# Kernel tail: the last residual block, its sum of squares, the final norm and the output stores of the second token tile, cut into finer pieces

A Trainium2 kernel in raw Bass, reviewed for correctness before it was run.

## The reference

~~~python
import math
import jax, jax.numpy as jnp
from jax import lax
import numpy as np
D_MODEL = 2048
BATCH = 1
SEQ = 256
DEPTH = 2
N_EVEN = (DEPTH + 1) // 2
N_ODD = DEPTH // 2
HEAD_DIM = 128
FOX_HEADS = (D_MODEL // 2) // HEAD_DIM
RET_HEADS = (D_MODEL // 2) // HEAD_DIM
FOX_WIDTH = FOX_HEADS * HEAD_DIM
RET_WIDTH = RET_HEADS * HEAD_DIM
Q_BLOCK = 128
RET_CHUNK = 128
S5_WIDTH = D_MODEL // 2
S5_GROUP = 16
S5_GROUPS = S5_WIDTH // S5_GROUP
S5_STATE = 64
CONV_WIDTH = D_MODEL // 2
CONV_K = 3
MEM_LEN = 256
XA_HEADS = 4
XA_HEAD_DIM = 128
XA_WIDTH = XA_HEADS * XA_HEAD_DIM
D_FF = 4 * D_MODEL
EVEN_IN = 3 * FOX_WIDTH + FOX_HEADS + 4 * RET_WIDTH
ODD_IN = S5_WIDTH + 3 * CONV_WIDTH
MIX_OUT = FOX_WIDTH + RET_WIDTH
EPS = 1e-6
ROPE_BASE = 10000.0
kernel_name = 'hybrid_fox_retnet_s5_shortconv_trunk'
F32 = jnp.float32
def rmsnorm(x, g):
    xf = x.astype(F32)
    y = xf * lax.rsqrt(jnp.mean(xf * xf, axis=-1, keepdims=True) + EPS)
    return (y * g.astype(F32)).astype(x.dtype)
def to_heads(t, n_heads):
    b, l, _ = t.shape
    return t.reshape(b, l, n_heads, -1).transpose(0, 2, 1, 3)
def fox_attention(q, k, v, f_logit):
    b, h, l, d = q.shape
    nq = l // Q_BLOCK
    c = jnp.cumsum(jax.nn.log_sigmoid(f_logit.astype(F32)), axis=1).transpose(0, 2, 1)
    qb = q.reshape(b, h, nq, Q_BLOCK, d).transpose(2, 0, 1, 3, 4)
    cb = c.reshape(b, h, nq, Q_BLOCK).transpose(2, 0, 1, 3)
    kpos = jnp.arange(l)
    scale = d ** -0.5
    def block(args):
        qi, ci, i = args
        s = jnp.einsum('bhqd,bhkd->bhqk', qi, k, preferred_element_type=F32) * scale
        s = s + ci[..., None] - c[:, :, None, :]
        qpos = i * Q_BLOCK + jnp.arange(Q_BLOCK)
        s = jnp.where(qpos[:, None] >= kpos[None, :], s, -jnp.inf)
        p = jax.nn.softmax(s, axis=-1)
        return jnp.einsum('bhqk,bhkd->bhqd', p.astype(v.dtype), v)
    o = lax.map(block, (qb, cb, jnp.arange(nq)))
    return o.transpose(1, 0, 3, 2, 4).reshape(b, l, h * d)
def rotary(t):
    d = t.shape[-1]
    l = t.shape[2]
    half = d // 2
    inv = ROPE_BASE ** (-jnp.arange(half, dtype=F32) / half)
    ang = jnp.arange(l, dtype=F32)[:, None] * inv[None, :]
    cos, sin = jnp.cos(ang), jnp.sin(ang)
    t1 = t[..., :half].astype(F32)
    t2 = t[..., half:].astype(F32)
    return jnp.concatenate([t1 * cos - t2 * sin, t1 * sin + t2 * cos], axis=-1).astype(t.dtype)
def retention(q, k, v):
    b, h, l, d = q.shape
    cs = RET_CHUNK
    n = l // cs
    q = rotary(q)
    k = rotary(k) * (d ** -0.5)
    log_g = jnp.log1p(-jnp.exp2(-5.0 - jnp.arange(h, dtype=F32)))
    pos = jnp.arange(cs, dtype=F32)
    diff = pos[:, None] - pos[None, :]
    dmask = jnp.where(diff >= 0, jnp.exp(log_g[:, None, None] * jnp.maximum(diff, 0.0)), 0.0)
    zeta = jnp.exp(log_g[:, None] * (cs - 1 - pos)[None, :])
    xi = jnp.exp(log_g[:, None] * (pos + 1)[None, :])
    g_chunk = jnp.exp(log_g * cs)
    qc = q.reshape(b, h, n, cs, d)
    kc = k.reshape(b, h, n, cs, d)
    vc = v.reshape(b, h, n, cs, d)
    s = jnp.einsum('bhnid,bhnjd->bhnij', qc, kc, preferred_element_type=F32) * dmask[None, :, None]
    o_intra = jnp.einsum('bhnij,bhnje->bhnie', s, vc.astype(F32))
    kv = jnp.einsum('bhnjd,hj,bhnje->nbhde', kc.astype(F32), zeta, vc.astype(F32))
    def step(r, kv_n):
        return g_chunk[None, :, None, None] * r + kv_n, r
    _, r_prev = lax.scan(step, jnp.zeros_like(kv[0]), kv)
    o_cross = jnp.einsum('bhnid,nbhde->bhnie', qc.astype(F32), r_prev) * xi[None, :, None, :, None]
    o = (o_intra + o_cross).reshape(b, h, l, d)
    mu = jnp.mean(o, axis=-1, keepdims=True)
    var = jnp.mean(jnp.square(o - mu), axis=-1, keepdims=True)
    o = (o - mu) * lax.rsqrt(var + EPS)
    return o.transpose(0, 2, 1, 3).reshape(b, l, h * d)
def s5_mixer(u, a_re, a_im, b_re, b_im, c_re, c_im, d_skip, log_step, w_glu):
    bsz, l, _ = u.shape
    uf = u.astype(F32).reshape(bsz, l, S5_GROUPS, S5_GROUP)
    lam = lax.complex(jnp.minimum(a_re.astype(F32), -1e-4), a_im.astype(F32))
    step = jnp.exp(log_step.astype(F32))
    a_bar = jnp.exp(lam * step)
    b_bar = ((a_bar - 1.0) / lam)[..., None] * lax.complex(b_re.astype(F32), b_im.astype(F32))
    bu = jnp.einsum('blgc,gpc->blgp', uf.astype(jnp.complex64), b_bar)
    a_seq = jnp.broadcast_to(a_bar, (l,) + a_bar.shape)
    def combine(e1, e2):
        a1, b1 = e1
        a2, b2 = e2
        return a1 * a2, a2 * b1 + b2
    states = jax.vmap(lambda bu_b: lax.associative_scan(combine, (a_seq, bu_b), axis=0)[1])(bu)
    c_mat = lax.complex(c_re.astype(F32), c_im.astype(F32))
    y = jnp.einsum('blgp,gcp->blgc', states, c_mat).real + d_skip.astype(F32) * uf
    y = y.reshape(bsz, l, S5_WIDTH)
    g = jax.nn.gelu(y)
    return (g * jax.nn.sigmoid(g @ w_glu.astype(F32))).astype(u.dtype)
def short_conv_mixer(h, gate_b, gate_c, conv_w):
    z = gate_c * h
    rhs = conv_w[:, None, :].astype(z.dtype)
    y = lax.conv_general_dilated(z, rhs, window_strides=(1,), padding=[(CONV_K - 1, 0)],
                                 dimension_numbers=('NWC', 'WIO', 'NWC'),
                                 feature_group_count=z.shape[-1])
    return gate_b * y
def even_mixer(xn, w_in, b_forget, w_out):
    proj = xn @ w_in
    cuts = [FOX_WIDTH, 2 * FOX_WIDTH, 3 * FOX_WIDTH, 3 * FOX_WIDTH + FOX_HEADS,
            3 * FOX_WIDTH + FOX_HEADS + RET_WIDTH, 3 * FOX_WIDTH + FOX_HEADS + 2 * RET_WIDTH,
            3 * FOX_WIDTH + FOX_HEADS + 3 * RET_WIDTH]
    fq, fk, fv, ff, rq, rk, rv, rg = jnp.split(proj, cuts, axis=-1)
    fox = fox_attention(to_heads(fq, FOX_HEADS), to_heads(fk, FOX_HEADS), to_heads(fv, FOX_HEADS), ff + b_forget)
    ret = retention(to_heads(rq, RET_HEADS), to_heads(rk, RET_HEADS), to_heads(rv, RET_HEADS))
    ret = (jax.nn.silu(rg.astype(F32)) * ret).astype(xn.dtype)
    return jnp.concatenate([fox.astype(xn.dtype), ret], axis=-1) @ w_out
def odd_mixer(xn, w_in, a_re, a_im, b_re, b_im, c_re, c_im, d_skip, log_step, w_glu, conv_w, w_out):
    proj = xn @ w_in
    cuts = [S5_WIDTH, S5_WIDTH + CONV_WIDTH, S5_WIDTH + 2 * CONV_WIDTH]
    u, h, gb, gc = jnp.split(proj, cuts, axis=-1)
    ssm = s5_mixer(u, a_re, a_im, b_re, b_im, c_re, c_im, d_skip, log_step, w_glu)
    conv = short_conv_mixer(h, gb, gc, conv_w).astype(xn.dtype)
    return jnp.concatenate([ssm, conv], axis=-1) @ w_out
def cross_attention(xn, memn, wq, wkv, wo):
    b, l, _ = xn.shape
    m = memn.shape[1]
    q = (xn @ wq).reshape(b, l, XA_HEADS, XA_HEAD_DIM)
    k, v = jnp.split(memn @ wkv, 2, axis=-1)
    k = k.reshape(b, m, XA_HEADS, XA_HEAD_DIM)
    v = v.reshape(b, m, XA_HEADS, XA_HEAD_DIM)
    s = jnp.einsum('blhd,bmhd->bhlm', q, k, preferred_element_type=F32) * (XA_HEAD_DIM ** -0.5)
    p = jax.nn.softmax(s, axis=-1)
    o = jnp.einsum('bhlm,bmhd->blhd', p.astype(v.dtype), v).reshape(b, l, XA_WIDTH)
    return o @ wo
def sq_relu_mlp(xn, w1, w2):
    return jnp.square(jax.nn.relu(xn @ w1)) @ w2
def setup_inputs(seed: int = 0) -> dict:
    key = jax.random.key(seed)
    ks = jax.random.split(key, 32)
    def nrm(k, shape, scale):
        return jax.random.normal(k, shape, F32) * scale
    def gain(k, shape):
        return 1.0 + 0.05 * jax.random.normal(k, shape, F32)
    n_idx = jnp.arange(S5_STATE, dtype=F32)
    a_im0 = jnp.broadcast_to(math.pi * n_idx, (N_ODD, S5_GROUPS, S5_STATE))
    return {
        'x': nrm(ks[0], (BATCH, SEQ, D_MODEL), 1.0),
        'mem': nrm(ks[1], (BATCH, MEM_LEN, D_MODEL), 1.0),
        'norm_mix': gain(ks[2], (DEPTH, D_MODEL)),
        'norm_xattn': gain(ks[3], (DEPTH, D_MODEL)),
        'norm_mlp': gain(ks[4], (DEPTH, D_MODEL)),
        'norm_mem': gain(ks[5], (D_MODEL,)),
        'norm_final': gain(ks[6], (D_MODEL,)),
        'ab_w_in': nrm(ks[7], (N_EVEN, D_MODEL, EVEN_IN), D_MODEL ** -0.5),
        'ab_b_forget': 3.0 + 0.1 * jax.random.normal(ks[8], (N_EVEN, FOX_HEADS), F32),
        'ab_w_out': nrm(ks[9], (N_EVEN, MIX_OUT, D_MODEL), MIX_OUT ** -0.5),
        'cd_w_in': nrm(ks[10], (N_ODD, D_MODEL, ODD_IN), D_MODEL ** -0.5),
        's5_a_re': -0.5 + 0.01 * jax.random.normal(ks[11], (N_ODD, S5_GROUPS, S5_STATE), F32),
        's5_a_im': a_im0 + 0.01 * jax.random.normal(ks[12], (N_ODD, S5_GROUPS, S5_STATE), F32),
        's5_b_re': nrm(ks[13], (N_ODD, S5_GROUPS, S5_STATE, S5_GROUP), (2 * S5_GROUP) ** -0.5),
        's5_b_im': nrm(ks[14], (N_ODD, S5_GROUPS, S5_STATE, S5_GROUP), (2 * S5_GROUP) ** -0.5),
        's5_c_re': nrm(ks[15], (N_ODD, S5_GROUPS, S5_GROUP, S5_STATE), (2 * S5_STATE) ** -0.5),
        's5_c_im': nrm(ks[16], (N_ODD, S5_GROUPS, S5_GROUP, S5_STATE), (2 * S5_STATE) ** -0.5),
        's5_d': nrm(ks[17], (N_ODD, S5_GROUPS, S5_GROUP), 1.0),
        's5_log_step': jax.random.uniform(ks[18], (N_ODD, S5_GROUPS, S5_STATE), F32,
                                          minval=math.log(1e-3), maxval=math.log(1e-1)),
        's5_w_glu': nrm(ks[19], (N_ODD, S5_WIDTH, S5_WIDTH), S5_WIDTH ** -0.5),
        'conv_w': nrm(ks[20], (N_ODD, CONV_K, CONV_WIDTH), CONV_K ** -0.5),
        'cd_w_out': nrm(ks[21], (N_ODD, MIX_OUT, D_MODEL), MIX_OUT ** -0.5),
        'xa_wq': nrm(ks[22], (DEPTH, D_MODEL, XA_WIDTH), D_MODEL ** -0.5),
        'xa_wkv': nrm(ks[23], (DEPTH, D_MODEL, 2 * XA_WIDTH), D_MODEL ** -0.5),
        'xa_wo': nrm(ks[24], (DEPTH, XA_WIDTH, D_MODEL), XA_WIDTH ** -0.5),
        'mlp_w1': nrm(ks[25], (DEPTH, D_MODEL, D_FF), D_MODEL ** -0.5),
        'mlp_w2': nrm(ks[26], (DEPTH, D_FF, D_MODEL), D_FF ** -0.5),
    }
def reference(x, mem, norm_mix, norm_xattn, norm_mlp, norm_mem, norm_final,
              ab_w_in, ab_b_forget, ab_w_out, cd_w_in,
              s5_a_re, s5_a_im, s5_b_re, s5_b_im, s5_c_re, s5_c_im, s5_d, s5_log_step, s5_w_glu,
              conv_w, cd_w_out, xa_wq, xa_wkv, xa_wo, mlp_w1, mlp_w2):
    memn = rmsnorm(mem, norm_mem)
    h = x
    for layer in range(DEPTH):
        xn = rmsnorm(h, norm_mix[layer])
        if layer % 2 == 0:
            e = layer // 2
            mix = even_mixer(xn, ab_w_in[e], ab_b_forget[e], ab_w_out[e])
        else:
            o = layer // 2
            mix = odd_mixer(xn, cd_w_in[o], s5_a_re[o], s5_a_im[o], s5_b_re[o], s5_b_im[o],
                            s5_c_re[o], s5_c_im[o], s5_d[o], s5_log_step[o], s5_w_glu[o],
                            conv_w[o], cd_w_out[o])
        h = h + mix.astype(h.dtype)
        xa = cross_attention(rmsnorm(h, norm_xattn[layer]), memn, xa_wq[layer], xa_wkv[layer], xa_wo[layer])
        h = h + xa.astype(h.dtype)
        ff = sq_relu_mlp(rmsnorm(h, norm_mlp[layer]), mlp_w1[layer], mlp_w2[layer])
        h = h + ff.astype(h.dtype)
    return rmsnorm(h, norm_final)
_drawn_inputs = setup_inputs
def setup_inputs(seed=0):
    import zlib
    import numpy as np
    out = dict(_drawn_inputs(seed))
    spreads = {}
    factors = {'norm_xattn': 8.0,
     'norm_mem': 5.629,
     'ab_b_forget': 23.907,
     's5_a_re': 64.0,
     's5_a_im': 47.704,
     's5_b_re': 64.0,
     's5_b_im': 64.0,
     's5_c_re': 64.0,
     's5_c_im': 64.0,
     's5_log_step': 56.36}
    for name, (base, spread) in spreads.items():
        noise = np.random.default_rng([zlib.crc32(name.encode()), seed]).standard_normal(out[name].shape)
        drawn = base * np.exp(spread * noise) if base else spread * noise
        out[name] = __import__('jax').numpy.asarray(drawn.astype(out[name].dtype))
    for name, factor in factors.items():
        out[name] = (out[name] * factor).astype(out[name].dtype)
    return out
~~~

## The kernel before

This version passed the check below.

Parts that the change does not touch are left out, as marked.

~~~python
from contextlib import ExitStack
import concourse.bass as bass
import numpy as np
from concourse import mybir
F32 = mybir.dt.float32
F32R = mybir.dt.float32r
BF16 = mybir.dt.bfloat16
I32 = mybir.dt.int32
ACT = mybir.ActivationFunctionType
ALU = mybir.AluOpType
AX = mybir.AxisListType
P = 128
D = 2048
L = 256
TOK = L // P
NB = 512
BLOCKS = D // NB
FF = 4 * D
EPS = 1e-6
HD = 128
HALVES = 8
RING = 4
CHUNK = 1024
CHUNKS = FF // CHUNK
G, GC, ST = 64, 16, 64
Q = G // 2
T8 = 8
J = L // T8
GW = T8 * GC
NEG = -1.0e30
MIX, XAT, MLP, MEM = 0, 32, 64, 96
# ... lines 32 to 51 left out
Q_ORDER = [(0, 0), (1, 0), (2, 0), (0, 1), (1, 1), (2, 1), (3, 0), (3, 1)]
Q_DONE = [Q_ORDER.index((hh, 1)) + 1 for hh in range(4)]
UNIT_BLOCKS = {"full": 1, "wide": 1, "pair": 2, "seq": 2, "mixed": 4, "heads": 2, "query": 2}
S_BEHIND = {(0, 5): (("p5", 0), ("p5", 1)), (0, 7): (("p3", 0), ("p3", 1)),
# ... lines 56 to 58 left out
GROUPS = (4, CHUNKS - 1)
S_SLOT = {"p1": 0, "p5": 0, "p3": 2, "p7": 1, "p6": 0, "p2": 2, "p4": 0}
S_KT = {"p1": (0, 0), "p2": (4, 0), "p4": (4, 1), "p6": (8, 0), "p7": (8, 1), "p3": (12, 0), "p5": (12, 1)}
# ... lines 62 to 71 left out
                n += 1
    return at, n
PLACE_OF, CHUNK_HALVES = half_places()
FIRST_HALVES = 2 * HALVES + CHUNK_HALVES - PLACE_OF[2, 0]
def trunk(nc, x, mem, norm_final, ab_w_in, ab_b_forget,
          ab_w_out, cd_w_in, s5_d, s5_w_glu, cd_w_out, xa_wq, xa_wkv, xa_wo, mlp_w1, mlp_w2,
          rope, decay_in, tri, causal, eye, x_t, mem_t, gains, s5_rates, s5_bc, fb_d, out):
    ctx = ExitStack()
    with ctx:
        def sb(name, shape, dt=F32):
            return ctx.enter_context(nc.sbuf_tensor(name, shape, dt))
        def sem(name):
            return ctx.enter_context(nc.semaphore(name))
        h = sb("h", [P, TOK, D])
        x2 = sb("x2", [P, 2, 16, L], F32R)
        xt = [x2[:, n] for n in range(2)]
        yt = [sb(f"yt_{n}", [P, 16, L], F32R) for n in ("hi", "lo")]
        raw = sb("raw", [P, RING, 4, NB])
        whi = sb("whi", [P, RING, 2, NB], F32R)
        wlo = sb("wlo", [P, RING, 2, NB], F32R)
        ident = sb("ident", [P, P])
        mask = sb("mask", [P, P])
        cs = sb("cs", [P, 2, TOK, HD // 2])
        gain = sb("gain", [P, 7 * 16 + 24])
        bfor = sb("bfor", [P, 8])
        rstd = sb("rstd", [P, 16, TOK])
        ssq = sb("ssq", [P, TOK, BLOCKS])
        nrm = sb("nrm", [P, 4, 8])
        warm = sb("warm", [P, 2])
        junk = sb("junk", [P, TOK, NB], BF16)
        c8 = sb("c8", [8, 2, L])
        smx = sb("smx", [P, 2, 3, 2])
        kvk = sb("kvk", [P, 4, L])
        kvv = sb("kvv", [P, TOK, NB])
        A_SIZE = 11200
        arena = sb("arena", [P, A_SIZE])
        def view(at, n, pattern=None, p=P, **sizes):
            assert at + n <= A_SIZE
            a = arena[0:p, at:at + n]
            return a.rearrange(pattern, **sizes) if pattern else a
        memt = view(0, 4096, "p (t n) -> p t n", t=TOK)
        turned_in = view(4096, 4096, "p (k n) -> p k n", k=16)
        s5b = view(4480, 1024, "p (r q c) -> p r q c", r=2, q=Q)
        s5c = view(5504, 1024, "p (r q c) -> p r q c", r=2, q=Q)
        pw = view(6528, 576, "p (r k q) -> p r k q", r=2, k=9)
        pb = view(7104, 512, "p (r k q) -> p r k q", r=2, k=8)
        par = view(5504, 16 * 32, "p (k q) -> p k q", k=16)
        ptmp = view(6016, 512, "p (k q) -> p k q", k=16)
        etab = view(1024, 1024, "p (b q r w) -> p b q r w", b=2, q=2, r=2)
        vtmp = view(2048, 288)
        gtmp = view(2336, 288)
        vtmp2 = view(2624, 288)
        gtmp2 = view(4192, 288)
        vtmp3 = view(2912, 288)
        ksb = view(3200, 240, p=2 * 2 * GC)
# ... lines 127 to 157 left out
        YB, Y_FIRST = 4, 12
        CB = J // T8
        SCAN_STEPS = T8 - 1 + 2 * (CB - 1)
        UT0 = view(0, 2112, "p (r q j) -> p r q j", r=2, q=Q)
        UT = UT0[:, :, :, 1:J + 1]
        S = view(2112, 2048, "p (r j q) -> p r j q", r=2, q=Q)
# ... lines 164 to 194 left out
        acc = ctx.enter_context(nc.psum_tensor("acc", [P, 4, NB], F32))
        tp = ctx.enter_context(nc.psum_tensor("tp", [P, 2, NB], F32))
        at = ctx.enter_context(nc.psum_tensor("at", [P, 2, NB], F32))
        fp_d = nc.dram_tensor("fp_d", [T8, Q, 2, P], F32, kind="Internal").ap()
        et_d = nc.dram_tensor("et_d", [P, Q, 2, GW], F32, kind="Internal").ap()
        ca_d = nc.dram_tensor("ca_d", [2, P, Q, GW], F32, kind="Internal").ap()
        k_d = nc.dram_tensor("k_d", [GC, G, 240], F32, kind="Internal").ap()
        u_d = nc.dram_tensor("u_d", [2, Q * GC, L], F32, kind="Internal").ap()
        r_d = nc.dram_tensor("r_d", [1, L], F32, kind="Internal").ap()
        kv_d = nc.dram_tensor("kv_d", [2, P, 1024], F32, kind="Internal").ap()
        t_d = nc.dram_tensor("t_d", [P, G, GW], F32, kind="Internal").ap()
        c_d = nc.dram_tensor("c_d", [8, L], F32, kind="Internal").ap()
        y_d = nc.dram_tensor("y_d", [2, L, Q * GC], F32, kind="Internal").ap()
# ... lines 208 to 273 left out
        E_UNITS = [("rq", 0), ("rk", 0), ("rv", 0), ("rg", 0), ("rq", 1), ("rk", 1), ("rv", 1),
                   ("rg", 1), ("fq", 0), ("fk", 0), ("fv", 0), ("fq", 1), ("fk", 1), ("fv", 1)]
        FW = 1024
        E_COL = {"fq": 0, "fk": FW, "fv": 2 * FW, "rq": 3 * FW + 8, "rk": 4 * FW + 8,
                 "rv": 5 * FW + 8, "rg": 6 * FW + 8}
        O_UNITS = [("u", 0), ("u", 1), ("h", 0), ("gc", 0), ("gb", 0), ("h", 1), ("gc", 1), ("gb", 1)]
        O_KIND = ["wide", "heads"] + 6 * ["full"]
        O_COL = {"u": 0, "h": 1024, "gb": 2048, "gc": 3072}
        OUT_ORDER = (2, 3, 0, 1)
        TAB_CHUNKS = (4, 5, 6, 7)
        FACTOR_T, STORE_T = 16, 26
        DVE_T = [32 + 6 * k - 2 for k in range(16)]
        CHUNK_T = [32 + 6 * k + 1 for k in range(16)]
        SIN_T = 11
        X8_T, SCAN_T, Y_T = 25, 39, 53
        SWAP_T = (49, 51, 52)
        SCALE = float(HD) ** -0.5
# ... lines 291 to 296 left out
        OB = 4 + 14 + 4 + 2 + 4 + 8 * CHUNKS - 2 * GROUPS[0] - 1
        S_AT = [HALVES * (4 + 14 + 4 + 2)]
        S_AT.append(S_AT[0] + GROUPS[0] * (CHUNK_HALVES - 4 * HALVES) + HALVES * (4 * CHUNKS + 8 + 2 + 1 + 2 + 2))
        S_END = [at_ + FIRST_HALVES + (g - 1) * CHUNK_HALVES + PLACE_OF[2, 0] for at_, g in zip(S_AT, GROUPS)]
# ... lines 301 to 306 left out
        def tp_token(p):
            return tp_free[p.n["tp"] % 2], p.at("tp", 0, by=2) + 1
        def root_count(m):
            return m + 1 if m < 2 else m + 3
        def table_parts(coef, power, q0, n):
# ... lines 312 to 323 left out
        def split_weights(t, kind, i):
            v = t[:, i % RING]
            return v.rearrange("p a n -> p (a n)").rearrange("p (k n) -> p k n", k=8) if kind in ("heads", "query") else v
        def parity(p, back):
            return (p.n["block"] - back) % 2
        @block.sync
        def _(sp):
# ... lines 331 to 506 left out
            def s5_loads(s):
# ... lines 508 to 515 left out
                for k in (s - Y_T - 3, s - Y_T - 2):
                    if 0 <= k < 16:
                        b = k % 4
                        if k == 0:
                            sp.wait_ge(t_out, 16 * T8)
                            for c in range(2):
                                sp.wait_ge(ca_out[c], 32 * 8)
                        sp.wait_ge(at_full, at_before_y + max(k - 3, 0))
                        for r in range(2):
                            sp.dma_start(CAb[b][ST * r:ST * r + ST], ca_d[r].rearrange("(s p) q w -> p s q w", s=2)[
                                :, :, 2 * k:2 * k + 2, :]).then_inc(ca_in[b], 16)
                        sp.dma_start(Tc[b], t_d.rearrange("p (s q) w -> p s q w", s=2)[
                            :, :, 2 * k:2 * k + 2, :]).then_inc(t_in[b], 16)
            for o, (name, g) in enumerate(O_UNITS):
                load(O_KIND[o], cd_w_in[0], [O_COL[name] + g * NB], hook=lambda i, o=o: s5_loads(8 * o + 2 * i))
            for o in range(2):
                load("pair", cd_w_out[0], [2 * o * NB, (2 * o + 1) * NB], row0=1024,
                     hook=lambda i, o=o: s5_loads(8 * (8 + o) + 2 * i))
            load("seq", s5_w_glu[0], [0, NB])
            load("pair", cd_w_out[0], [0, NB])
            sp.wait_ge(at_full, at_before_y + 16)
            sp.wait_ge(kv_out, 32)
            sp.dma_start(kvk[:, :, :], kv_d[0].rearrange("p (h n) -> p h n", h=4)).then_inc(kv_in, 16)
            sp.dma_start(kvv[:, :, :], kv_d[1].rearrange("p (t n) -> p t n", t=TOK)).then_inc(kv_in, 16)
            load("pair", cd_w_out[0], [2 * NB, 3 * NB])
            load("query", xa_wq[1], [0])
            load("mixed", xa_wo[1], [n * NB for n in range(4)])
            blend_loads(1)
            for t in range(TOK):
                sp.wait_ge(fin_ready, t + 1)
                sp.dma_start(out[0][t * P:(t + 1) * P, D // 2:D], fin[:, t, D // 2:D]).then_inc(out_done, 16)
            sp.wait_ge(out_done, 16 * BLOCKS)
        @block.tensor
        def _(pe):
            p = Place()
            p.n = {"half": 0, "unit": 0, "block": 0, "tp": 0, "hid": 0}
            x_tok, y_tok = ({kt: (lo_put, first + kt // 2 + 1) for kt in range(16)} for first in (8, 0))
            def first_unit(src, tok, after):
                hi, lo = src
                for i, (blk, kt0, opens, closes) in enumerate(plan("full")):
                    w = i % RING
                    parts = [(acc[:, 2 * blk + t, :], kk, slice(t * P, (t + 1) * P))
                             for kk in range(2) for t in range(TOK)]
                    pe.wait_ge(hi_put, i + 1)
                    pe.wait_ge(hi_ready, i + 1)
                    for a, kk, c in parts:
                        pe.matmul(a, hi[:, kt0 + kk, c], whi[:, w, kk], start=opens and kk == 0, stop=False)
                    for kk in range(2):
                        wait_tp_read(pe, tok.pop(kt0 + kk))
                    for a, kk, c in parts:
                        pe.matmul(a, lo[:, kt0 + kk, c], whi[:, w, kk], start=False, stop=False)
                    pe.wait_ge(lo_ready, i + 1)
                    for a, kk, c in parts:
                        last = pe.matmul(a, hi[:, kt0 + kk, c], wlo[:, w, kk], start=False, stop=closes and kk == 1)
                    last.then_inc(half_used, 1)
                    after(i)
                p.bump("half", 8)
                p.bump("unit")
                p.bump("block", UNIT_BLOCKS["full"])
            def unit(kind, src, tok, after=None, order=(0, 1, 2, 3), kbase=0):
                hi, lo = src
                for i, (blk, kt0, opens, closes) in enumerate(plan(kind, order, kbase)):
                    par = (p.n["block"] + blk) % 2
                    if opens and p.n["block"] + blk >= 2:
# ... lines 580 to 597 left out
            def final_pair(tok):
# ... lines 599 to 617 left out
                for i in range(4, 8):
                    pe.wait_ge(lo_ready, p.at("half", i + 1))
                    last = half(i, 0)
                    if i % 2:
                        last.then_inc(tail_done, 1)
                for i in range(4, 8):
                    half(i, 1).then_inc(half_used, 1)
# ... lines 625 to 912 left out
            def wide_unit(tok, after):
                n0, par_ = p.n["at"], p.n["block"] % 2
                banks = [at[:, (n0 + d) % 2, :] for d in range(2)] + [acc[:, 2 * par_ + d, :] for d in range(2)]
                for i in range(HALVES):
# ... lines 917 to 921 left out
                    for hh, o in enumerate(banks):
                        if i == 0 and hh < 2:
                            pe.wait_ge(at_free[(n0 + hh) % 2], (n0 + hh) // 2)
                        elif i == 0 and hh == 2:
                            pe.wait_ge(acc_free[par_], p.at("block", 0, by=2))
                        c = slice(hh * P, (hh + 1) * P)
                        narrow_first = i > 0 and hh % 2 == 1
# ... lines 929 to 1184 left out
        def _(act):
# ... lines 1186 to 1203 left out
            def unit(kind="full", slot=None):
# ... lines 1205 to 1210 left out
                p.bump("block", UNIT_BLOCKS[kind])
            def scaled(dst, row, func=ACT.Copy, back=1, off=0):
                act.wait_ge(half_used, p.at("half", off))
                act.wait_ge(*((rstd_ready, row + 1) if row < 8 else (rstd8, 1)))
                par = parity(p, back)
                for t in range(TOK):
                    last = act.activation(dst[:, t, :], acc[:, 2 * par + t, :], func, scale=rstd[:, row, t:t + 1])
                last.then_inc(acc_free[par], 1)
            def hi_parts(dst, kt0, row=None, banks=(0, 1)):
                for b in banks:
# ... lines 1221 to 1232 left out
                    p.bump("tp")
            def hi_given(dst, kt0, row, landed, parts=(0, 1)):
                act.wait_ge(landed, 16)
                for b in parts:
# ... lines 1237 to 1241 left out
            def copy_tp(dsts):
                for dst, w in dsts:
                    act.wait_ge(tp_full, p.at("tp", 1))
                    act.activation(dst, tp[:, p.n["tp"] % 2, 0:w], ACT.Copy).then_inc(tp_free[p.n["tp"] % 2], 1)
                    p.bump("tp")
            def flat(t3):
                return t3.rearrange("p a n -> p (a n)")
            def squares(src, n):
                if p.n.get("ssq"):
                    act.wait_ge(ssq_ready, p.n["ssq"])
                p.bump("ssq")
                for t in range(TOK):
                    last = act.activation(junk[:, t], src[:, t, n * NB:(n + 1) * NB], ACT.Square,
                                          accum_out=ssq[:, t, n:n + 1])
                last.then_inc(ssq_ready, 1)
            def root(m, w=2):
                act.wait_ge(var_ready, root_count(m))
                act.activation(nrm[:, 1, 0:w], nrm[:, 0, 0:w], ACT.Sqrt).then_inc(sd_ready, 1)
            def h_squares(n, back):
                wait_freed(act, p, back)
# ... lines 1262 to 1279 left out
            def s5_tables(t):
# ... lines 1281 to 1289 left out
                act.wait_ge(at_full, n + 1)
                act.activation(ksb[:, 112:240], at[2 * 2 * GC:P, n % 2, 0:GW], ACT.Copy).then_inc(k_part, 1)
                p.bump("at")
                act.dma_start(et_d[:, 2 * k:2 * k + 2].rearrange("p q r w -> p (q r w)"),
# ... lines 1294 to 1300 left out
            for u in range(4):
# ... lines 1302 to 1333 left out
                unit("full", slot)
            def softmax_exp(causal, scale=None, row=None):
                n, m = p.n["at"], p.bump("sm") - 1
                act.wait_ge(sm_max, m + 1)
# ... lines 1338 to 1346 left out
            def hi_head(kt):
                act.wait_ge(tp_full, p.at("tp", 1))
                act.activation(yt[0][:, kt, :], tp[:, p.n["tp"] % 2, 0:L], ACT.Copy).then_inc(hi_put, 1)
                p.bump("his")
                p.bump("tp")
# ... lines 1352 to 1369 left out
            def even_slots(e, i):
                prev = E_UNITS[e - 1] if e else None
                if e == 0 and i == 3:
                    act.wait_ge(half_used, p.at("half"))
                    act.wait_ge(cst["ff"], 16)
                    act.activation(wf2[:, :, 0:8], wff[:, :, 0:8], ACT.Copy).then_inc(ff_hi, 1)
                if e == 1 and i == 1:
                    p.bump("at")
# ... lines 1378 to 1399 left out
                if prev and i == 3:
# ... lines 1401 to 1412 left out
                    else:
                        scaled(gate, 1, ACT.Silu)
                        act.wait_ge(var_ready, 3 + prev[1])
                        act.activation(nrm[:, 1, :], nrm[:, 0, :], ACT.Sqrt).then_inc(sd_ready, 1)
                if prev and prev[0] == "rv":
                    if 4 <= i <= 7:
# ... lines 1419 to 1425 left out
            def ro_copy(hh):
                act.wait_ge(tp_full, p.at("tp", 1))
                b = p.n["tp"] % 2
                act.activation(ro[:, :, hh * P:(hh + 1) * P], tp[:, b, 0:L].rearrange("p (t n) -> p t n", t=TOK),
                               ACT.Copy).then_inc(tp_free[b], 1)
                p.bump("tp")
            for e in range(len(E_UNITS)):
# ... lines 1433 to 1457 left out
            def attention_and_out(layer, first, mlp_row):
                b0 = p.n["block"]
                h0 = p.n["half"]
                def copy_query(hh):
                    act.wait_ge(half_used, h0 + Q_DONE[hh])
                    par_ = (b0 + hh // 2) % 2
                    act.activation(qT[:, hh, :], acc[:, 2 * par_ + hh % 2, 0:L], ACT.Copy)\
                       .then_inc(acc_free[par_] if hh % 2 else q_ready, 1)
                def query_slots(i):
                    first(i)
# ... lines 1468 to 1502 left out
            def hidden_squares(j, kt0, wide, hid=hid):
# ... lines 1504 to 1506 left out
                else:
                    act.wait_ge(acc_free[parity(p, 2 - j)], p.at("block", j - 2, by=2) + 1)
                v = hid[:, 2 * j:2 * j + 2, :]
                act.activation(v, v, ACT.Relu).then_inc(hid_relu, 1)
                act.wait_ge(hid_relu, p.bump("hid"))
                act.activation(yt[0][:, kt0 + 2 * j:kt0 + 2 * j + 2, :], v, ACT.Square)
                act.activation(v, v, ACT.Square).then_inc(hid_sq, 1)
            def s_split(layer, name, j):
                n = S_SLOT[name]
# ... lines 1516 to 1554 left out
            def form_slots(i):
                if i == 2:
                    act.wait_ge(form_sum, p.at("s", 1))
                    act.activation(yt[0][:, 12:16, :], hid2[:, :, :], ACT.Copy).then_inc(form_hi, 1)
                if i == 3:
                    act.activation(yt[0][:, 8:12, :], hid[:, :, :], ACT.Copy).then_inc(form_hi, 1)
            def blend_chunks(layer, row):
                wide_at[0] = p.n["at"]
# ... lines 1563 to 1609 left out
            def swap_states(n):
                j = slice(T8 * n, T8 * n + T8) if n < 2 else slice(2 * T8, J)
                act.wait_ge(scan_part, n + 1)
                if n:
                    act.wait_ge(swap_im, n)
                act.activation(swap[n], S[ST:P, 0, j, :], ACT.Copy).then_inc(swap_out, 1)
                act.wait_ge(swap_out, n + 1)
                act.activation(S[ST:P, 0, j, :], S[0:ST, 1, j, :], ACT.Copy).then_inc(swap_re, 1)
                act.wait_ge(swap_re, n + 1)
                act.activation(S[0:ST, 1, j, :], swap[n], ACT.Copy).then_inc(swap_im, 1)
            def s5_slots(t):
                if t in SWAP_T:
# ... lines 1622 to 1640 left out
            def odd_slots(o, i):
# ... lines 1642 to 1655 left out
                if prev and prev[0] == "gb" and i == 5:
                    for b in range(2):
                        act.wait_ge(gb_prod, 2 * prev[1] + b + 1)
                        act.activation(yt[0][:, 8 + 4 * prev[1] + 2 * b:8 + 4 * prev[1] + 2 * b + 2, :],
                                       cv[:, 2 * b:2 * b + 2, :], ACT.Copy).then_inc(hi_put, 1)
                        p.bump("his")
                        p.bump("tp")
# ... lines 1663 to 1679 left out
            unit("pair", conv_out_slots)
            def open_gate(b, par_, off):
                act.wait_ge(half_used, p.at("half", off))
                for t in range(TOK):
                    last = act.activation(sg[:, t, b * NB:(b + 1) * NB], acc[:, 2 * par_ + t, :], ACT.Sigmoid)
                last.then_inc(acc_free[par_], 1)
            def glu_slots(i):
                if i == 0:
                    hi_parts(xt, 4)
                if i == 6:
                    open_gate(0, parity(p, 0), 4)
            unit("seq", glu_slots)
            def gate_slots(i):
                if i == 1:
                    hi_parts(yt, 0)
                if i == 2:
                    open_gate(1, parity(p, 1), 0)
                if i == 4:
                    hi_parts(yt, 4)
            unit("pair", gate_slots)
            def last_slots(i):
                if i == 2:
                    h_squares(0, 2)
                if i == 4:
                    h_squares(1, 1)
                if i in (3, 5):
                    hi_parts(xt, 0 if i == 3 else 4, XAT + 16)
            unit("pair", last_slots)
            def xq1_first(i):
                if i == 1:
                    h_squares(2, 2)
                if i in (2, 3):
                    hi_parts(xt, 8 + 4 * (i - 2), XAT + 16)
                if i == 4:
                    h_squares(3, 1)
                if i == 5:
                    root(5)
            attention_and_out(1, xq1_first, MLP + 16)
            def last_pair(i):
                if i == 2:
                    h_squares(0, 2)
                if i == 4:
                    h_squares(1, 1)
            blend_chunks(1, 6)
            unit("pair", lambda i: own_squares(i, 4))
            unit("pair", last_pair)
            act.wait_ge(ssq_ready, p.n["ssq"])
            for t in range(TOK):
                for n in (2, 3):
                    act.wait_ge(tail_add, 2 * t + n - 1)
                    if 2 * t + n > 2:
                        act.wait_ge(tail_sq, 2 * t + n - 2)
                    act.activation(junk[:, t], h[:, t, n * NB:(n + 1) * NB], ACT.Square,
                                   accum_out=ssq[:, t, n:n + 1]).then_inc(tail_sq, 1)
                act.wait_ge(var_ready, root_count(7) + t)
                act.activation(nrm[:, 1, t:t + 1], nrm[:, 0, t:t + 1], ACT.Sqrt).then_inc(sd_ready, 1)
                if t == 0:
                    act.wait_ge(hg_ready, 2)
                act.wait_ge(rstd_ready, 8 + t)
                hb = fin[:, t, 0:D // 2]
                act.activation(hb, hb, ACT.Copy, scale=rstd[:, 7, t:t + 1]).then_inc(fin_act, 1)
                act.wait_ge(fin_act, t + 1)
                act.dma_start(out[0][t * P:(t + 1) * P, 0:D // 2], hb).then_inc(out_done, 16)
        @block.vector
        def _(dve):
            dve.memset(idle[:, :], 0.0).then_inc(idle_set, 1)
            p = Place()
            p.n = {"half": 0, "unit": 0, "block": 0, "tp": 0, "his": 0, "at": 0, "hid": 0}
            steps = [0]
            def link(ins):
                steps[0] += 1
                ins.then_inc(dve_step, 1)
                dve.wait_ge(dve_step, steps[0])
            def unit(kind="full", slot=None, ahead=None):
                for i in range(HALVES):
                    if ahead:
                        ahead(i)
                    dve.wait_ge(hi_ready, p.at("half", i + 1))
                    n = p.n["half"] + i
                    dve.tensor_tensor(split_weights(wlo, kind, n), half_weights(raw, kind, i),
                                      split_weights(whi, kind, n).bitcast(F32), ALU.subtract).then_inc(lo_ready, 1)
                    if slot:
                        slot(i)
                p.bump("half", 8)
                p.bump("unit")
                p.bump("block", UNIT_BLOCKS[kind])
            def lo_parts(dst, kt0, row=None, src=None, banks=(0, 1)):
                for b in banks:
                    dve.wait_ge(hi_put, p.at("his", 1))
                    bk = p.n["tp"] % 2
# ... lines 1770 to 1782 left out
                    p.bump("tp")
            def lo_given(dst, kt0, row, parts=(0, 1)):
                for b in parts:
                    dve.wait_ge(hi_put, p.at("his", 1))
# ... lines 1787 to 1792 left out
            def add_block(n, blk_back, off, row=None):
                dve.wait_ge(half_used, p.at("half", off))
                par_ = parity(p, blk_back)
                for t in range(TOK):
# ... lines 1797 to 1799 left out
                    else:
                        last = dve.scalar_tensor_tensor(out=hb, in0=acc[:, 2 * par_ + t, :],
                                                        scalar=rstd[:, row, t:t + 1], in1=hb,
                                                        op0=ALU.mult, op1=ALU.add)
                last.then_inc(acc_free[par_], 1)
            def mean_square(m):
                dve.wait_ge(ssq_ready, 4 * (m + 1))
                link(dve.tensor_reduce(nrm[:, 2, 0:2], ssq[:, :, :], AX.X, ALU.add))
                dve.tensor_scalar(nrm[:, 0, 0:2], nrm[:, 2, 0:2], 1.0 / D, EPS, ALU.mult, ALU.add)\
                   .then_inc(var_ready, 1)
            def inverse_root(dst, w, count, at_=0):
                dve.wait_ge(sd_ready, count)
                ms, sd, r, e = (nrm[:, k, at_:at_ + w] for k in range(4))
# ... lines 1813 to 1816 left out
            def rms(m, count):
                inverse_root(rstd[:, m, :], 2, count).then_inc(rstd_ready, 1)
            dve.wait_ge(cst["gains"], 16)
            lo_given(yt, 0, MEM, (0,))
# ... lines 1821 to 1874 left out
            for u in range(4):
# ... lines 1876 to 1888 left out
                unit("full", slot)
            def softmax_max(causal, scale=None, row=None, ahead=0):
                n, m = p.n["at"] + ahead, p.bump("sm") - 1
                dve.wait_ge(at_full, n + 1)
# ... lines 1893 to 1947 left out
            def ro_stats(hh):
# ... lines 1949 to 1953 left out
                if hh == 3:
# ... lines 1955 to 1957 left out
                    link(last)
                    dve.tensor_scalar(nrm[:, 0, :], mv[:, :, 1], EPS, None, ALU.add).then_inc(var_ready, 1)
            def even_slots(e, i):
                prev = E_UNITS[e - 1] if e else None
# ... lines 1962 to 1975 left out
                if e == 0 and i == 3:
                    rms(1, 2)
                    dve.wait_ge(rstd_ready, 2)
                    dve.tensor_scalar(rstd[:, 8, :], rstd[:, 1, :], SCALE, None, ALU.mult).then_inc(rstd8, 1)
                if e == 1 and i == 4:
                    p.bump("at")
# ... lines 1982 to 2008 left out
                if prev and prev[0] == "rg" and i == 4:
                    inverse_root(mv[:, :, 1], 8, 3 + prev[1]).then_inc(ro_stat, 1)
                if prev and prev[0] == "rv":
                    if i in (6, 7):
# ... lines 2013 to 2055 left out
            def attention_and_out(layer, first, m, mlp_row):
                def query_slots(i):
                    first(i)
                    if i == 6:
                        dve.wait_ge(rstd_ready, m + 1)
                        for row, f in ((9 + layer, SCALE), (11 + layer, -SCALE)):
                            last = dve.tensor_scalar(rstd[:, row, :], rstd[:, m, :], f, None, ALU.mult)
# ... lines 2063 to 2093 left out
            def wide_sums(layer):
# ... lines 2095 to 2099 left out
                for hh in (2, 3):
                    dve.wait_ge(*((wide_done, 1 + 2 * layer) if hh == 2 else (half_used, p.at("half"))))
                    ins = dve.tensor_reduce(hid[:, hh, :], bank_halves(acc[:, 2 * parity(p, 1) + hh % 2, :]),
                                            AX.X, ALU.add)
                ins.then_inc(acc_free[parity(p, 1)], 1)
            def head_sum(u, hh):
                dve.wait_ge(half_used, p.at("half", used[u - 1, 4 + hh] - p.n["half"]))
# ... lines 2107 to 2109 left out
                if hh % 2:
                    ins.then_inc(acc_free[par_], 1)
            def head_lo(u, j):
                dve.wait_ge(hid_sq, p.at("hid", 1))
# ... lines 2114 to 2117 left out
            def s_lo(layer, name, j):
# ... lines 2119 to 2123 left out
                used[name, j] = p.n["half"]
            def evict(layer, nth, name, bank, into):
                dve.wait_ge(half_used, p.at("half", used[name, 1] - p.n["half"]))
                if p.at("s") * 7 + nth > 0:
# ... lines 2128 to 2266 left out
            def wide_slots(i, layer, m):
# ... lines 2268 to 2272 left out
                if i == 7:
                    rms(m, root_count(m))
                    dve.wait_ge(rstd_ready, m + 1)
                    square, negative = rstd[:, 13 + layer, :], rstd[:, (8, 15)[layer], :]
                    link(dve.tensor_tensor(square, rstd[:, m, :], rstd[:, m, :], ALU.mult))
# ... lines 2278 to 2296 left out
            def hidden_sum(hh):
# ... lines 2298 to 2301 left out
                if hh % 2:
                    ins.then_inc(acc_free[par_], 1)
            def hidden_lo(j, kt0):
                dve.wait_ge(hid_sq, p.at("hid", 1))
# ... lines 2306 to 2405 left out
            def u_sum(g, hh):
# ... lines 2407 to 2422 left out
                elif hh % 2:
                    total.then_inc(acc_free[par_], 1)
                    wait_freed(dve, p, back)
                else:
# ... lines 2427 to 2432 left out
            def odd_slots(o, i):
# ... lines 2434 to 2452 left out
                if prev and prev[0] == "gc" and i == 3:
# ... lines 2454 to 2456 left out
                    for tt in range(TOK):
                        last = dve.scalar_tensor_tensor(
                            out=hn[:, tt, :], in0=acc[:, 2 * par_ + tt, :], scalar=rstd[:, 4, tt:tt + 1],
                            in1=hn[:, tt, :], op0=ALU.mult, op1=ALU.mult)
                    last.then_inc(acc_free[par_], 1)
                if prev and prev[0] == "gc" and i == 6:
                    convolve(prev[1])
# ... lines 2464 to 2505 left out
                if i == 1:
                    add_block(0, 2, -2)
                if i == 3:
                    add_block(1, 1, 0)
                if i in (4, 6):
                    lo_parts(xt, 0 if i == 4 else 4, XAT + 16)
            unit("pair", last_slots)
            def xq1_first(i):
                if i in (1, 2):
                    add_block(1 + i, 3 - i, -2 if i == 1 else 0)
                if i in (2, 3):
                    lo_parts(xt, 8 + 4 * (i - 2), XAT + 16)
                if i == 5:
                    mean_square(5)
                if i == 6:
                    rms(5, root_count(5))
            p.bump("at", 8 + 16)
            attention_and_out(1, xq1_first, 5, MLP + 16)
            def last_pair(i):
                if i == 1:
                    add_block(0, 2, -2, 14)
                if i == 2:
                    add_block(1, 1, 0, 14)
            blend_chunks(1, 6)
            down(1, final=True)
            unit("pair", last_pair)
            dve.wait_ge(cst["gf"], 16)
            for t in range(TOK):
                for n in (2, 3):
                    dve.wait_ge(*((half_used, p.at("half", 2 * n - 6)) if t else (tail_done, n - 1)))
                    par_ = parity(p, 4 - n)
                    hb = h[:, t, n * NB:(n + 1) * NB]
                    dve.scalar_tensor_tensor(out=hb, in0=acc[:, 2 * par_ + t, :], scalar=rstd[:, 14, t:t + 1], in1=hb,
                                             op0=ALU.mult, op1=ALU.add).then_inc(tail_add, 1)
                dve.wait_ge(ssq_ready, 4 * 7 + 2)
                dve.wait_ge(tail_sq, 2 * t + 2)
                link(dve.tensor_reduce(nrm[:, 2, t:t + 1], ssq[:, t, :], AX.X, ALU.add))
                dve.tensor_scalar(nrm[:, 0, t:t + 1], nrm[:, 2, t:t + 1], 1.0 / D, EPS, ALU.mult, ALU.add)\
                   .then_inc(var_ready, 1)
                inverse_root(rstd[:, 7, t:t + 1], 1, root_count(7) + t, t).then_inc(rstd_ready, 1)
                dve.wait_ge(rstd_ready, 8 + t)
                dve.scalar_tensor_tensor(out=fin[:, t, D // 2:D], in0=h[:, t, D // 2:D], scalar=rstd[:, 7, t:t + 1],
                                         in1=gfin[:, D // 2:D], op0=ALU.mult, op1=ALU.mult).then_inc(fin_ready, 1)
        @block.gpsimd
        def _(pool):
            steps = [0]
            def link(ins):
                steps[0] += 1
                ins.then_inc(pool_step, 1)
                pool.wait_ge(pool_step, steps[0])
            def tt(o, a, b, op):
                link(pool.tensor_tensor(o, a, b, op))
            def ts(o, a, s1, s2, op0, op1=None):
                if s2 is None:
                    link(pool.tensor_scalar(o, a, s1, None, op0))
                else:
                    link(pool.tensor_scalar(o, a, s1, s2, op0, op1))
            def wait_block(b):
                pool.wait_ge(acc_free[b % 2], b // 2 + 1)
            pool.dma_start(trit[:, :], tri).then_inc(cst["tri"], 16)
            pool.wait_ge(ssq_ready, BLOCKS)
            pool.dma_start(wff, ab_w_in[0][:, 3 * FW:3 * FW + P].rearrange("(k p) n -> p k n", p=P))\
                .then_inc(cst["ff"], 16)
            def load_decay(g, hh):
                n = at_before_ret + 4 * g + hh - 2
                if g or hh >= 2:
                    pool.wait_ge(at_free[n % 2], n // 2 + 1)
                pool.dma_start(dec[:, hh % 2, :], decay_in[:, 4 * g + hh, :]).then_inc(dec_in[hh % 2], 16)
            rotated = [0]
            def rotary(b):
# ... lines 2576 to 2634 left out
            T = {n: par[:, i, :] for n, i in par_of.items()}
            X = [ptmp[:, i, :] for i in range(16)]
# ... lines 2637 to 2757 left out
            for i in range(T8):
                pool.dma_start(t_d.rearrange("(c i) g w -> i c g w", i=T8)[i], k_d[:, :, 112 - GC * i:240 - GC * i]).then_inc(t_out, 16)
            pool.wait_ge(rstd_ready, 5)
            pool.dma_start(r_d[0].rearrange("(p t) -> p t", t=TOK), rstd[:, 4, :]).then_inc(r_out, 16)
            pool.wait_ge(r_out, 16)
            pool.dma_start(row4, r_d.to_broadcast([P, L])).then_inc(r_in, 16)
# ... lines 2764 to 2776 left out
            for k0, k1 in ((0, Y_FIRST), (Y_FIRST, 16)):
                for b in range(YB):
                    pool.wait_ge(y_out[b], 16 * (k1 // YB))
                for s in range(2):
                    c0, c1 = 2 * GC * k0, 2 * GC * k1
                    pool.dma_start(yy[:, :, s * NB + c0:s * NB + c1],
                                   y_d[s].rearrange("(t p) n -> p t n", p=P)[:, :, c0:c1]).then_inc(y_in[s], 16)
            pool.wait_ge(lo_ready, S_END[1])
            pool.dma_start(gfin, norm_final.rearrange("(a n) -> a n", a=1).to_broadcast([P, D]))\
# ... lines 2786 to 2793 left out
_INS = ["x", "mem", "norm_final", "ab_w_in", "ab_b_forget",
# ... lines 2795 to 2818 left out
def kernel(**inputs):
# ... lines 2820 to 2827 left out
    for name, a in given.items():
        arrays[f"in_{name}"] = a
        args.append(nc.dram_tensor(f"in_{name}", a.shape, mybir.dt.from_np(a.dtype), kind="ExternalInput").ap())
    args.append(nc.dram_tensor("out_0", (1, L, D), F32, kind="ExternalOutput").ap())
# ... lines 2832 to 2835 left out
~~~

## The change

The end of the kernel is a serial chain of residual add, squares, root, scaling and store. This version shortens it for the second token tile by halving its last 512-column block, so that ScalarE squares one half while VectorE adds the other. Most of the mean square, with the epsilon, is formed before the last partial sum arrives; that sum goes to a small new buffer `ssq_end` and is folded in by one fused multiply-add. The final scaling and the stores of that tile are also halved, so that the first store starts while the second half is being computed.

~~~diff
--- before.py
+++ after.py
@@ -95,8 +95,9 @@
         gain = sb("gain", [P, 7 * 16 + 24])
         bfor = sb("bfor", [P, 8])
         rstd = sb("rstd", [P, 16, TOK])
         ssq = sb("ssq", [P, TOK, BLOCKS])
+        ssq_end = sb("ssq_end", [P, 2])
         nrm = sb("nrm", [P, 4, 8])
         warm = sb("warm", [P, 2])
         junk = sb("junk", [P, TOK, NB], BF16)
         c8 = sb("c8", [8, 2, L])
@@ -540,12 +541,12 @@
             load("pair", cd_w_out[0], [2 * NB, 3 * NB])
             load("query", xa_wq[1], [0])
             load("mixed", xa_wo[1], [n * NB for n in range(4)])
             blend_loads(1)
-            for t in range(TOK):
-                sp.wait_ge(fin_ready, t + 1)
-                sp.dma_start(out[0][t * P:(t + 1) * P, D // 2:D], fin[:, t, D // 2:D]).then_inc(out_done, 16)
-            sp.wait_ge(out_done, 16 * BLOCKS)
+            for n, (t, c0, c1) in enumerate(((0, D // 2, D), (1, D // 2, 3 * D // 4), (1, 3 * D // 4, D))):
+                sp.wait_ge(fin_ready, n + 1)
+                sp.dma_start(out[0][t * P:(t + 1) * P, c0:c1], fin[:, t, c0:c1]).then_inc(out_done, 16)
+            sp.wait_ge(out_done, 16 * 6)
         @block.tensor
         def _(pe):
             p = Place()
             p.n = {"half": 0, "unit": 0, "block": 0, "tp": 0, "hid": 0}
@@ -1723,24 +1724,40 @@
             blend_chunks(1, 6)
             unit("pair", lambda i: own_squares(i, 4))
             unit("pair", last_pair)
             act.wait_ge(ssq_ready, p.n["ssq"])
-            for t in range(TOK):
-                for n in (2, 3):
-                    act.wait_ge(tail_add, 2 * t + n - 1)
-                    if 2 * t + n > 2:
-                        act.wait_ge(tail_sq, 2 * t + n - 2)
-                    act.activation(junk[:, t], h[:, t, n * NB:(n + 1) * NB], ACT.Square,
-                                   accum_out=ssq[:, t, n:n + 1]).then_inc(tail_sq, 1)
+            pieces = [(0, 2, 0, NB), (0, 3, 0, NB), (1, 2, 0, NB), (1, 3, 0, L), (1, 3, L, NB)]
+            def tail_square(m):
+                t, n, c0, c1 = pieces[m]
+                act.wait_ge(tail_add, m + 1)
+                if m:
+                    act.wait_ge(tail_sq, m)
+                into = ssq_end[:, 0:1] if m == 4 else ssq[:, t, n:n + 1]
+                act.activation(junk[:, t, c0:c1], h[:, t, n * NB + c0:n * NB + c1], ACT.Square,
+                               accum_out=into).then_inc(tail_sq, 1)
+            def tail_root(t):
                 act.wait_ge(var_ready, root_count(7) + t)
                 act.activation(nrm[:, 1, t:t + 1], nrm[:, 0, t:t + 1], ACT.Sqrt).then_inc(sd_ready, 1)
+            def tail_scale(t, parts):
                 if t == 0:
                     act.wait_ge(hg_ready, 2)
                 act.wait_ge(rstd_ready, 8 + t)
-                hb = fin[:, t, 0:D // 2]
-                act.activation(hb, hb, ACT.Copy, scale=rstd[:, 7, t:t + 1]).then_inc(fin_act, 1)
-                act.wait_ge(fin_act, t + 1)
-                act.dma_start(out[0][t * P:(t + 1) * P, 0:D // 2], hb).then_inc(out_done, 16)
+                w = D // 2 // parts
+                for e in range(parts):
+                    hb = fin[:, t, e * w:(e + 1) * w]
+                    act.activation(hb, hb, ACT.Copy, scale=rstd[:, 7, t:t + 1]).then_inc(fin_act, 1)
+                for e in range(parts):
+                    act.wait_ge(fin_act, t + e + 1)
+                    act.dma_start(out[0][t * P:(t + 1) * P, e * w:(e + 1) * w], fin[:, t, e * w:(e + 1) * w])\
+                        .then_inc(out_done, 16)
+            tail_square(0)
+            tail_square(1)
+            tail_root(0)
+            tail_scale(0, 1)
+            for m in (2, 3, 4):
+                tail_square(m)
+            tail_root(1)
+            tail_scale(1, 2)
         @block.vector
         def _(dve):
             dve.memset(idle[:, :], 0.0).then_inc(idle_set, 1)
             p = Place()
@@ -2529,24 +2546,40 @@
             blend_chunks(1, 6)
             down(1, final=True)
             unit("pair", last_pair)
             dve.wait_ge(cst["gf"], 16)
-            for t in range(TOK):
-                for n in (2, 3):
-                    dve.wait_ge(*((half_used, p.at("half", 2 * n - 6)) if t else (tail_done, n - 1)))
-                    par_ = parity(p, 4 - n)
-                    hb = h[:, t, n * NB:(n + 1) * NB]
-                    dve.scalar_tensor_tensor(out=hb, in0=acc[:, 2 * par_ + t, :], scalar=rstd[:, 14, t:t + 1], in1=hb,
-                                             op0=ALU.mult, op1=ALU.add).then_inc(tail_add, 1)
-                dve.wait_ge(ssq_ready, 4 * 7 + 2)
-                dve.wait_ge(tail_sq, 2 * t + 2)
-                link(dve.tensor_reduce(nrm[:, 2, t:t + 1], ssq[:, t, :], AX.X, ALU.add))
-                dve.tensor_scalar(nrm[:, 0, t:t + 1], nrm[:, 2, t:t + 1], 1.0 / D, EPS, ALU.mult, ALU.add)\
-                   .then_inc(var_ready, 1)
-                inverse_root(rstd[:, 7, t:t + 1], 1, root_count(7) + t, t).then_inc(rstd_ready, 1)
+            def tail_block(t, n, c0, c1):
+                dve.wait_ge(*((half_used, p.at("half", 2 * n - 6)) if t else (tail_done, n - 1)))
+                bank = acc[:, 2 * parity(p, 4 - n) + t, c0:c1]
+                hb = h[:, t, n * NB + c0:n * NB + c1]
+                dve.scalar_tensor_tensor(out=hb, in0=bank, scalar=rstd[:, 14, t:t + 1], in1=hb,
+                                         op0=ALU.mult, op1=ALU.add).then_inc(tail_add, 1)
+            def tail_scaled(t, parts):
+                w = D // 2 // parts
                 dve.wait_ge(rstd_ready, 8 + t)
-                dve.scalar_tensor_tensor(out=fin[:, t, D // 2:D], in0=h[:, t, D // 2:D], scalar=rstd[:, 7, t:t + 1],
-                                         in1=gfin[:, D // 2:D], op0=ALU.mult, op1=ALU.mult).then_inc(fin_ready, 1)
+                for e in range(parts):
+                    c = slice(D // 2 + e * w, D // 2 + (e + 1) * w)
+                    dve.scalar_tensor_tensor(out=fin[:, t, c], in0=h[:, t, c], scalar=rstd[:, 7, t:t + 1],
+                                             in1=gfin[:, c], op0=ALU.mult, op1=ALU.mult).then_inc(fin_ready, 1)
+            tail_block(0, 2, 0, NB)
+            tail_block(0, 3, 0, NB)
+            dve.wait_ge(ssq_ready, 4 * 7 + 2)
+            dve.wait_ge(tail_sq, 2)
+            link(dve.tensor_reduce(nrm[:, 2, 0:1], ssq[:, 0, :], AX.X, ALU.add))
+            dve.tensor_scalar(nrm[:, 0, 0:1], nrm[:, 2, 0:1], 1.0 / D, EPS, ALU.mult, ALU.add).then_inc(var_ready, 1)
+            inverse_root(rstd[:, 7, 0:1], 1, root_count(7), 0).then_inc(rstd_ready, 1)
+            tail_scaled(0, 1)
+            tail_block(1, 2, 0, NB)
+            tail_block(1, 3, 0, L)
+            tail_block(1, 3, L, NB)
+            dve.wait_ge(tail_sq, 4)
+            link(dve.tensor_reduce(nrm[:, 2, 1:2], ssq[:, 1, :], AX.X, ALU.add))
+            link(dve.tensor_scalar(ssq_end[:, 1:2], nrm[:, 2, 1:2], 1.0 / D, EPS, ALU.mult, ALU.add))
+            dve.wait_ge(tail_sq, 5)
+            dve.tensor_scalar(nrm[:, 0, 1:2], ssq_end[:, 0:1], 1.0 / D, ssq_end[:, 1:2], ALU.mult, ALU.add)\
+               .then_inc(var_ready, 1)
+            inverse_root(rstd[:, 7, 1:2], 1, root_count(7) + 1, 1).then_inc(rstd_ready, 1)
+            tail_scaled(1, 2)
         @block.gpsimd
         def _(pool):
             steps = [0]
             def link(ins):
~~~

## The check

The check is the build for the chip, then a run in the instruction-level simulator with its race detector on. The run must end, and the outputs must be finite and agree with the reference within bounds. The ways it can end:

A. it passes
B. a data race: two accesses to the same memory (SBUF, PSUM or DRAM) that nothing orders, a PSUM bank conflict among them
C. a semaphore race: a wait that different increments can meet, or an increment or clear that is not ordered with a wait and can change what the wait sees
D. deadlock or hang: instructions wait on each other for ever, whether the build finds the cycle, the simulator stops, or the run times out
E. NaN or inf turns up in an output or on the way
F. wrong values: finite, but they differ from the reference by more than the check allows
G. a read of memory that was never written or still holds another tile's data, or an access out of bounds
H. the build refuses the kernel: no space, an operand or instruction that the hardware rules do not allow, or a check of the builder such as low-precision accumulation
I. the chip stops the program with an error

## The review, before the run

**`tail_add` (VectorE to ScalarE).** `tail_block` runs five times: two for t=0 and three for t=1. `tail_square(m)` waits `tail_add` at `m + 1`, so 1 to 5. The order of `pieces` matches the order of the `tail_block` calls, so each square reads columns that have already been added. VectorE issues the fifth add before it waits `tail_sq, 4`, so no cycle forms.

**`tail_sq` (ScalarE to VectorE).** There are five increments, and each piece after the first waits for the one before it. VectorE waits 2, 4 and 5. At 4, `ssq[:, 1, 2]` and `ssq[:, 1, 3]` are written. Columns 0 and 1 are covered by `dve.wait_ge(ssq_ready, 4 * 7 + 2)`, passed earlier on the same engine.

**`ssq_end`.** ScalarE writes column 0 for m=4 while VectorE may be writing column 1, which are different bytes. Column 0 is read only after `dve.wait_ge(tail_sq, 5)`. Column 1 is written through `link(...)`, so the same-engine read is semaphore-ordered. Neither column is read before it is written.

**`h`.** ScalarE may square columns 1536:1792 of tile 1 while VectorE adds into 1792:2048; these are disjoint. `tail_scaled(1, 2)` reads `h` after `tail_sq` 5, which implies `tail_add` 5, so VectorE's read of its own writes is ordered.

**`junk`.** Pieces 2, 3 and 4 write 0:512, 0:256 and 256:512 of `junk[:, 1]`. The `tail_sq` waits order them.

**PSUM.** The two halves of block 3 come from one bank, both read by VectorE after the same `half_used` wait. TensorE has finished that bank by then. For t=0 the `tail_done` waits are 1 and 2, as before.

**Root chain.** `var_ready` is incremented once per tile, and the intermediate `tensor_scalar` into `ssq_end` increments only `dve_step`. With `root_count(7)` equal to 10, ScalarE waits 10 and 11, and `inverse_root` waits `sd_ready` at 10 and 11. `rstd_ready` is waited at 8 and 9. All of these match the old version.

**`fin_act`.** One increment comes from t=0 and two from t=1. The waits `t + e + 1` are 1, then 2 and 3. The two t=1 copies are issued back to back, but they complete in order on one engine, as existing runs of `half_used` and `hi_put` increments do. Each DMA reads only its own 512 columns.

**`fin_ready` and `out_done`.** VectorE increments `fin_ready` three times and SP waits 1, 2, 3. The column ranges 1024:2048, 1024:1536 and 1536:2048 match the slices written. SP issues three stores and ScalarE three, so `16 * 6` = 96 is exact, and `out_done` is waited only at its total. The stores cover both tiles completely.

**Numerics.** The mean square becomes `end/D + (sum/D + EPS)`, the same quantity with a slightly different rounding order. `L` is 256, half of `NB`, so the halves tile the block.

**Build.** `ssq_end` costs 8 bytes per partition. The visible SBUF tensors add up to about 207,500 bytes, against about 208 KiB usable, as the Trainium skill's SBUF page gives it, and hidden allocations could use some of the rest. The final `tensor_scalar` mixes an immediate with a `[P, 1]` pointer scalar. The Trainium skill's page on DVE scalar operands speaks of an immediate beside another scalar of its own dtype, so the mix is legal.

**Hidden users.** The omitted Pool lines produce `hg_ready`, whose wait is unchanged. Another waiter on `tail_add`, `fin_act` or `out_done` would matter, but the old exact counts for `fin_act` and `out_done` leave little room for one.

The place that deserves the least trust is the fused `tensor_scalar` with `ssq_end` in both roles. It has one input from another engine and one from its own, and both are closed by waits directly above it.

Chances: A 0.93, B 0.02, C 0.01, D 0.01, E 0.003, F 0.007, G 0.005, H 0.014, I 0.001.

Forecast: A

## The result

The version passed the check. It also gave the right result on a Trainium2 chip.

## Which parts matter

Each of these was run through the same check:

- the change without its part at lines 544 to 547 (from `for t in range(TOK):`) of the kernel before: failed with a data race ("RaceCondition: Single-core race (core 0) / READ(arena) without proper synchronization with prior op WRITE(arena) which is DVE instruction #2141, but this READ is only synchronized with DVE instructions through #2140. The current op is SDMA packets on HWDGE queue of SP (qSPDynamicHW) engines 0,1,2,3,4,5,6,7,8,9,10,11,12,13,14,15 (#583 on engine 0). / Prior Instruction I-22778 : DVE TensorScalarPtr out=[dt.float32@arena_set+5632:[[11200, 128], [1, 512]]] in=[dt.float32@h_set+3584:[[4096, 128], [1, 512]], dt.float32@rstd_set+15:[[32, 128], [1, 1]], dt.float")
- the change without its part at lines 2533 to 2548 (from `for t in range(TOK):`) of the kernel before: deadlocked ("DeadlockException: Deadlock detected! / simulate(): machine quiescent with 10 timeline(s) still parked — deadlock: /   core 0 I-1105: parked on SemWait { wait: SyncWait { sync_type: semaphore, id: 245, ant_name: Some("fin_ready"), wait_mode: sem_ge_imm, wait_value: Some(2), wait_reg: None }, receive_overhead_ns: 0 }")

## Why

The change splits the second token tile's tail into finer steps, so nearly every risk is a semaphore total that must move on two engines together. In the shown lines they all do, and two runs with a part left out show what happens when one side stays behind.

**`fin_ready`, VectorE to SP.** `tail_scaled(0, 1)` increments once and `tail_scaled(1, 2)` twice, three in all. SP waits `fin_ready, n + 1`, which is 1, 2, 3. It then stores columns 1024:2048 of tile 0, and 1024:1536 and 1536:2048 of tile 1, exactly the slices written.

With the old SP loop kept, its second wait is 2 but its store covers all of 1024:2048 of tile 1. The run failed with a data race. The prior write named reads `h_set+3584`, which is 2048 + 1536, column 1536 of tile 1, where the second of the two new pieces starts. That write makes the third increment, which the old loop never waits for.

**`tail_add` and `tail_sq`, VectorE and ScalarE.** Five adds meet five squares, each waiting `tail_add, m + 1`. In the new code VectorE issues its fifth add before `dve.wait_ge(tail_sq, 4)`, so no cycle forms.

With the old VectorE loop kept there are only four adds. On ScalarE, the fifth square, waiting for `tail_add` 5, comes before `tail_root(1)`. On the old VectorE, the four adds come before `inverse_root`, which waits for the second root. VectorE therefore waits for ScalarE, which waits for an add that does not exist. The run deadlocked with 10 timelines parked. The printed one waits `fin_ready` at 2, the value VectorE would give after that root. The other nine are not printed, so the cycle is read from the code.

**`ssq_end`.** ScalarE writes column 0 with piece 4, and VectorE writes column 1 inside `link(...)`. The fused step reads both after `dve.wait_ge(tail_sq, 5)`. Waiting 4 there would leave the read of column 0 unordered with its write, which might not have happened yet. Dropping the `link` would leave column 1 read behind its own write with no semaphore tied to that write. Neither slip was run.

**`h`.** ScalarE squares 1536:1792 of tile 1 while VectorE may add into 1792:2048; these are disjoint. The final scaling comes after `tail_sq` 5, which implies the fifth add.

**Root chain.** The extra `tensor_scalar` increments only the step semaphore inside `link`. `var_ready` still rises once per tile, to 10 and 11, as `root_count(7) + t` expects. Attaching `var_ready` to that partial step would let ScalarE take the root too early (not run).

**Stores.** Three stores from SP and three from ScalarE give 16 * 6 = 96, the value of the last wait. ScalarE's copies of tile 1 are followed by waits 2 and 3 on `fin_act`, one per half.

**Numerics.** The mean square is `end/D + (sum/D + EPS)`, the same sum in another order.

The runs do not settle how much time is saved. No run leaves out the ScalarE part or the `ssq_end` declaration alone. The bodies of `inverse_root` on VectorE and `h_squares` on ScalarE are partly left out.

## On a chip

A simulator pass leaves open whether waits that suffice in the model also suffice in silicon; here the stated chip run gave the right result, though how many runs is not shown. The point most exposed is VectorE reading `ssq_end[:, 1:2]` just after writing it: the Trainium skill's page "VectorE: DVE Perf Modes" reports stale `[P,1]` scalars when no semaphore separates two such ops, and the code has `link(...)` there.

## The review in hindsight

The forecast was right. The deciding step was counting each semaphore with numbers on both sides: "VectorE increments `fin_ready` three times and SP waits 1, 2, 3", and "VectorE issues the fifth add before it waits `tail_sq, 4`, so no cycle forms". The two runs with a part left out fail at just those pairings, one with a race on columns 1536:2048 of tile 1 and one with a deadlock.

The place named as least trusted, the fused `tensor_scalar` over `ssq_end`, was closed correctly by its two waits. Neither run tests it alone (the deadlocked one leaves it out with the whole VectorE part), so the code and the passing result support that step. The review shows no real flaw.

## What to carry to other kernels

When one step is cut into several, recount every semaphore that the step increments, and check that each waiter covers only the piece its count stands for. Here an old consumer that waited 2 of 3 and read the whole range raced, and an old producer that gave 4 of 5 adds deadlocked. Also check final totals, such as `16 * 6` for six stores. Where a partial result feeds the next op of the same engine as a scalar, look for a semaphore between the two.
